# A change to a kernel

A Trainium2 kernel in Tile. Each change is traced through the code before it is run; then its result is given, and at the end why.

## The inputs

From the reference program:

~~~python
D_MODEL = 1024
BATCH = 1
SEQ = 256
DEPTH = 2
GRID_W = 64
CTX_LEN = 256
CONV_DIM = 256
CONV_GROUPS = 4
CONV_K = 3
POOL_DIM = 256
POOL_WINDOWS = (2, 4, 8, 16)
N_POOL = 4
POOL_GROUP_DIM = POOL_DIM // N_POOL
HEAD_DIM = 64
GQA_HEADS = 4
GQA_KV_HEADS = 2
GQA_DIM = GQA_HEADS * HEAD_DIM
GQA_SCALE = HEAD_DIM ** -0.5
MLA_HEADS = 4
MLA_NOPE_DIM = 64
MLA_ROPE_DIM = 32
MLA_QK_DIM = MLA_NOPE_DIM + MLA_ROPE_DIM
MLA_V_DIM = 64
MLA_Q_RANK = 256
MLA_KV_RANK = 128
MLA_DIM = MLA_HEADS * MLA_V_DIM
MLA_SCALE = MLA_QK_DIM ** -0.5
IN_LAYOUT = (("conv", 3 * CONV_DIM), ("pool", POOL_DIM), ("gqa_q", GQA_HEADS * HEAD_DIM),
             ("gqa_kv", 2 * GQA_KV_HEADS * HEAD_DIM), ("mla_q", MLA_Q_RANK), ("mla_kv", MLA_KV_RANK),
             ("mla_kr", MLA_ROPE_DIM))
D_IN = 3 * CONV_DIM + POOL_DIM + GQA_HEADS * HEAD_DIM + 2 * GQA_KV_HEADS * HEAD_DIM + MLA_Q_RANK + MLA_KV_RANK + MLA_ROPE_DIM
D_MIX = CONV_DIM + POOL_DIM + GQA_DIM + MLA_DIM
TOP_K = 2
~~~

The reference program's inputs, by name, type and shape:

~~~text
x: float32 [1, 256, 1024]
c: float32 [1, 1024]
ctx: float32 [1, 256, 1024]
c_ctx: float32 [1024]
w_mod: float32 [2, 1024, 6144]
b_mod: float32 [2, 6144]
norm1: float32 [2, 1024]
norm2: float32 [2, 1024]
w_in: float32 [2, 1024, 1952]
conv_w: float32 [2, 3, 256]
w_pool: float32 [2, 4, 64, 64]
pool_scale: float32 [2, 256]
gqa_q_norm: float32 [2, 64]
gqa_k_norm: float32 [2, 64]
mla_q_norm: float32 [2, 256]
mla_kv_norm: float32 [2, 128]
mla_w_uq: float32 [2, 256, 384]
mla_w_uk: float32 [2, 128, 256]
mla_w_uv: float32 [2, 128, 256]
mla_qk_q_norm: float32 [2, 96]
mla_qk_k_norm: float32 [2, 96]
w_out: float32 [2, 1024, 1024]
w_router: float32 [1024, 16]
b_router: float32 [16]
w_gate: float32 [2, 16, 1024, 1024]
w_up: float32 [2, 16, 1024, 1024]
w_down: float32 [2, 16, 1024, 1024]
~~~

## The kernel

This version passes the check below. Parts that the changes do not touch are left out, as marked.

~~~python
from contextlib import ExitStack
import numpy as np
import concourse.bass as bass
import concourse.tile as tile
from concourse import mybir
from concourse.bass import ds
from concourse._compat import with_exitstack
F32 = mybir.dt.float32
I32 = mybir.dt.int32
FR = mybir.dt.float32r
BF = mybir.dt.bfloat16
AF = mybir.ActivationFunctionType
ALU = mybir.AluOpType
AX = mybir.AxisListType
PSUM = bass.MemoryType.PSUM
ET = mybir.EngineType
D = 1024
EPS = 1e-6
GRID_W = 64
NE = 16
UNIT = 4096
NU = 11
BIG = 1e30
MAGIC = float(0x5F3759DF - 2 ** 31)
C_ID = 0
C_TRI = 128
C_IT = 256
C_GC, C_GS, C_MC, C_MS = 384, 448, 512, 544
C_RC = 576
C_E16 = 1088
C_E4 = 1104
C_II = 1108
C_AV = 1124
C_SW = 1132
C_PG = 1140
C_DT = 1144
C_W = 1400
def const_table():
    return np.stack([const_layer(0), const_layer(1)])
def const_layer(layer):
    c = np.zeros((128, C_W), np.float32)
    p = np.arange(128)
    c[:, C_ID:C_ID + 128] = np.eye(128, dtype=np.float32)
    c[:, C_TRI:C_TRI + 128] = (p[:, None] < p[None, :])
    c[:, C_IT:C_IT + 128] = -(p % (64 if layer else 32))[None, :]
    tok = np.arange(256)
    row = (tok // GRID_W).astype(np.float32)
    col = (tok % GRID_W).astype(np.float32)
    for rot, oc, os_ in ((64, C_GC, C_GS), (32, C_MC, C_MS)):
        n = rot // 4
        inv = np.power(np.float32(10000.0), -np.arange(n, dtype=np.float32) / np.float32(n)).astype(np.float32)
        ang = np.concatenate([row[:, None] * inv, col[:, None] * inv], axis=-1).astype(np.float32)
        for o, f in ((oc, np.cos), (os_, np.sin)):
            t = f(ang).astype(np.float32).reshape(2, 128, rot // 2)
            c[:, o:o + rot] = t.transpose(1, 0, 2).reshape(128, rot)
    t = np.arange(256)
    for ch in range(2):
        for half in range(2):
            w = (2, 4, 8, 16)[2 * ch + half]
            cnt = np.clip(t + w // 2, 0, 256) - np.clip(t - w // 2, 0, 256)
            c[64 * half:64 * half + 64, C_RC + 256 * ch:C_RC + 256 * ch + 256] = (1.0 / cnt)[None, :]
    c[:, C_E16:C_E16 + 16] = (16 - np.arange(16))[None, :]
    c[:, C_E4:C_E4 + 4] = (4 - np.arange(4))[None, :]
    c[:, C_II:C_II + 16] = (64 if layer else 32) * np.arange(16)[None, :]
    for i in range(4):
        for k in range(2):
            c[:, C_AV + 2 * i + k] = 128 * i + p + 1 if layer else 2 * (128 * i + p) + k + 1
    c[:, C_SW:C_SW + 6] = 1.0 / 64
    c[:, C_SW + 6] = 1.0 / 256
    c[:, C_SW + 7] = 1.0 / 128
    c[:, C_PG] = p // 32
    c[:, C_PG + 1] = p // 32 - 4
    if layer:
        c[:, C_DT:C_DT + 256] = 1 + np.arange(256)[None, :]
    else:
        c[:, C_DT:C_DT + 256] = 4096 + 128 * np.arange(256)[None, :] + (p - p // 32 + 4)[:, None]
    return c
ROLES = [
    dict(SM=0, PP=1, HT=2, HL=9, ZA=3, CV=4, CT=5, QQ=6, KK=7, A=(8, 4), B=(8, 10), O=(2, 10), BC=(4, 3),
         ring=[8, 9, 1, 7, 6, 4, 2, 10, 5, 3, 0]),
# ... lines 81 to 83 left out
DEPTH = 4
@with_exitstack
def dit_moe_kernel(ctx: ExitStack, tc, x, c, cctx_tok, c_ctx, w_mod, b_mod, norm1, norm2, w_in, conv_w, w_pool,
# ... lines 87 to 89 left out
    V, S, PE, G, SP = nc.vector, nc.scalar, nc.tensor, nc.gpsimd, nc.sync
    pool = ctx.enter_context(tc.tile_pool(name="main", bufs=1))
    dram = ctx.enter_context(tc.tile_pool(name="dram", bufs=1, space=bass.MemoryType.DRAM))
    psum = ctx.enter_context(tc.tile_pool(name="psum", bufs=1, space=PSUM))
    units = [pool.tile([128, UNIT], F32, name=f"u{i}", tag=f"u{i}") for i in range(NU)]
    x0 = pool.tile([128, 2, D], F32, name="x0")
    x1 = [pool.tile([128, D], F32, name=f"x{k + 2}", tag=f"x{k + 2}") for k in range(2)]
    gen = [0]
    def fresh(u, dt):
        gen[0] += 1
        units[u] = pool.tile([128, UNIT], dt, name=f"u{u}_{gen[0]}", tag=f"u{u}")
        return units[u]
    def fresh_x(k, dt):
        gen[0] += 1
        x1[k] = pool.tile([128, D], dt, name=f"x{k + 2}_{gen[0]}", tag=f"x{k + 2}")
        return x1[k]
    def X(i):
        return x0[:, i] if i < 2 else x1[i - 2]
    ident = pool.tile([128, 128], F32, name="ident")
    st = pool.tile([128, 64], F32, name="st")
    ab = pool.tile([128, 2, 2, 8], F32, name="ab")
    W = pool.tile([128, 3712], F32, name="W")
    wuq = W[:, 2688:3456].rearrange("p (k n) -> p k n", k=2)
    m_dram = dram.tile([2, 2, 6 * D], F32, name="m_dram")
    h2d = dram.tile([512 * 4, 256], F32, name="h2d")
    yd = dram.tile([4096 + 256 * 128, 256], F32, name="yd")
    hd = dram.tile([16 * 128, 256], F32, name="hd")
    def bank(tag="b", name="ps"):
        return psum.tile([128, 512], F32, name=name, tag=tag, bufs={"b": 2, "c": 2, "t": 2, "o": 1, "mod": 1}[tag])
    turn = [0]
    def bank2(name="ps"):
        turn[0] += 1
        return bank("bc"[turn[0] % 2], name=name)
    def bcast_row(src, n):
        return bass.AP(tensor=src.tensor, offset=src.offset, ap=[[0, 128], [1, n]])
    def rsqrt(y, v, hv, t):
        V.tensor_scalar(t.bitcast(I32), v.bitcast(I32), 1, None, op0=ALU.logical_shift_right)
        V.tensor_scalar(y.bitcast(I32), t.bitcast(I32), -1.0, MAGIC, op0=ALU.mult, op1=ALU.add)
        V.tensor_scalar(hv, v, 0.5, None, op0=ALU.mult)
        for _ in range(3):
            V.tensor_tensor(t, y, y, op=ALU.mult)
            V.tensor_tensor(t, t, hv, op=ALU.mult)
            V.scalar_tensor_tensor(y, t, 1.5, y, op0=ALU.subtract, op1=ALU.mult)
    def rsqrt1(y, v, hv, t):
        V.tensor_scalar(t.bitcast(I32), v.bitcast(I32), 1, None, op0=ALU.logical_shift_right)
        V.tensor_scalar(y.bitcast(I32), t.bitcast(I32), -1.0, MAGIC, op0=ALU.mult, op1=ALU.add)
        V.tensor_scalar(hv, v, 0.5, None, op0=ALU.mult)
        for _ in range(3):
            V.scalar_tensor_tensor(t, y, hv, y, op0=ALU.mult, op1=ALU.mult)
            V.scalar_tensor_tensor(y, t, 1.5, y, op0=ALU.subtract, op1=ALU.mult)
    def stats(i, n=1):
        return st[:, i:i + n]
    ctx.enter_context(tc.manual_schedule(engines={ET.SP}))
    big = []
    def big_load(dst, src):
        i = SP.dma_start(dst, src)
        if len(big) >= DEPTH:
            tc.add_manual_dep(i.ins, big[-DEPTH].ins.name,
                              mybir.DependencyInfo(mybir.DependencyClass.Sync, mybir.DependencyReason.DATA),
                              reason="bounded number of loads in flight")
        big.append(i)
    def cond(craw, sc):
        SP.dma_start(craw[:, 0], c.rearrange("o (p j) -> p (o j)", j=8))
        SP.dma_start(craw[:, 1], c_ctx.rearrange("(p j) -> p j", j=8))
        V.memset(sc, 0.0)
        for v in range(2):
            S.activation(sc[:, :, v], craw[:, v], AF.Silu)
        return sc
    def cond_at(a, b):
        return cond(W[:, a:a + 16].rearrange("p (v j) -> p v j", v=2), W[:, b:b + 256].rearrange("p (j m) -> p j m", j=8))
    sc0 = cond_at(3328, 3456)
    S.dma_start(ident, cst[0, :, C_ID:C_ID + 128])
    def mod_range(L, cc, stage, ureg, sc, after=None):
# ... lines 163 to 179 left out
        V.tensor_tensor(m, ps, m, op=ALU.add)
# ... lines 181 to 192 left out
    def mod_bc(dst, L, v, q):
        G.dma_start(dst, bcast_row(m_dram[L, v, 1024 * q:1024 * q + 1024], 1024))
    def layer_consts(L):
        R = ROLES[L]
        SM = units[R["SM"]]
        o = [C_W]
        def sm(n):
            a = SM[:, o[0]:o[0] + n]
            o[0] += n
            assert o[0] <= UNIT
            return a
        k = {}
        CS = k["CS"] = SM[:, 0:C_W]
# ... lines 206 to 240 left out
        CS, gg, gm, Cg, Sg, Cm, Sm = (K[n] for n in ("CS", "gg", "gm", "Cg", "Sg", "Cm", "Sm"))
# ... lines 242 to 257 left out
    def load_win(L, which, h):
        R = ROLES[L]
        wv = w_in[L].rearrange("(j p) n -> p j n", p=128)
        lo = (1024 if which == "A" else 0) + 512 * h
        n = min(512, 1952 - lo)
        t = units[R[which][h]][:, 0:8 * n].rearrange("p (j n) -> p j n", j=8)
        for q in range(2):
            big_load(t[:, 4 * q:4 * q + 4], wv[:, 4 * q:4 * q + 4, lo:lo + n])
        return t
    def attn_layer(L, K, win_a, mid, prefetch, combine):
        last = L == 1
        R = ROLES[L]
        strm = [0, 0, 1, 1]
        CS = K["CS"]
        nlat = 1 if last else 2
        NQ = 256 * nlat
# ... lines 274 to 277 left out
        XH = [W[:, 0:1024], W[:, 1024:2048]]
        order = [0, 1] if last else [1, 0]
        def split(h, l, src, eng):
            i = S.copy(h, src)
            eng.tensor_tensor(l, src, h.bitcast(F32), op=ALU.subtract)
            return i
        wring, slot = [], [0]
        def set_ring(ts):
            wring[:] = [t.rearrange("p (q n) -> p q n", q=2) for t in ts]
# ... lines 287 to 289 left out
        def follow(i, before):
            if before is not None:
                tc.add_manual_dep(i.ins, before.ins.name,
                                  mybir.DependencyInfo(mybir.DependencyClass.NoSync, mybir.DependencyReason.SCHED_ONLY),
                                  reason="the first stream goes ahead")
        def wslot(src):
            k = slot[0] % len(wring)
            slot[0] += 1
            n = int(np.prod(src.shape[1:]))
            h, l = (wring[k][:, q, 0:n] for q in range(2))
            if len(src.shape) == 3:
                h, l = (a_.rearrange("p (j n) -> p j n", j=src.shape[1]) for a_ in (h, l))
            i = split(h, l, src, V)
            if last and slot[0] <= 4:
                follow(i, combine.after)
            return h, l
# ... lines 306 to 333 left out
        if not last:
            set_ring([fresh_x(k, FR) for k in range(2)])
            early = [wslot(win_a[0][:, j, 0:512]) for j in range(2)]
            for j in range(8):
                for s in order:
                    o_ = raw[:, j, 256 * s:256 * s + 256]
                    A, B = ab[:, 1, s, j:j + 1], ab[:, 0, s, j:j + 1]
# ... lines 341 to 345 left out
        def mm3(ps, xh, xl, yh, yl, first, end):
            PE.matmul(ps, xh, yh, start=first, stop=False)
            PE.matmul(ps, xh, yl, start=False, stop=False)
            PE.matmul(ps, xl, yh, start=False, stop=end)
        if last:
            ZL = units[R["ZA"]][:, 0:2 * 928].rearrange("p (t n) -> p t n", t=2)
            ZC = units[R["ZA"]][:, 1856:1856 + 832].rearrange("p (t n) -> p t n", t=2)
        else:
            ZL = units[R["ZA"]][:, 0:4 * 928].rearrange("p (t n) -> p t n", t=4)
        def zp(s, a, b):
            if last and s == 1:
                lo = a - 256 if a < 512 else a - 512
                return ZC[:, 0:2, lo:lo + b - a]
            return ZL[:, 2 * s:2 * s + 2, a:b]
        def za(i, a, b):
            return zp(i // 2, a, b)[:, i % 2]
        QQ, KK = units[R["QQ"]], units[R["KK"]]
        QG = QQ[:, 0:2 * NQ].rearrange("p (k t) -> p k t", k=2)
        KG = QQ[:, 2 * NQ:2 * NQ + 512]
        QM = QQ[:, 2 * NQ + 512:6 * NQ + 512].rearrange("p (h t) -> p h t", h=4)
        if last:
            KM = QQ[:, 2048:4096].rearrange("p (h t) -> p h t", h=4)
            VM = units[R["ZA"]][:, 2688:3712].rearrange("p (t n) -> p t n", t=4)
        else:
            KM = KK[:, 0:2048].rearrange("p (h t) -> p h t", h=4)
            VM = KK[:, 2048:3072].rearrange("p (t n) -> p t n", t=4)
        PPu = units[R["PP"]]
        QKM = PPu[:, 0:1536].rearrange("p (t h d) -> p t h d", t=2, d=96)
        KM2 = PPu[:, 1536:3072].rearrange("p (t h d) -> p t h d", t=2, d=96)
        QN = PPu[:, 3072:3840].rearrange("p (t h d) -> p t h d", t=2, d=64)
        MT = W[:, 0:768].rearrange("p (k t c) -> p k t c", k=3, t=2)
        SQ = W[:, 768:1536].rearrange("p (t h d) -> p t h d", t=2, d=64)
# ... lines 378 to 380 left out
        def proj(tiles, seg, tags):
            kvonly = last and tiles[0] >= 2
            lo, hi = [(256, 512), (160, 416)][seg] if kvonly else [(0, 512), (0, 416)][seg]
            pss = [bank(t_) for t_ in tags]
            for j in range(8):
                wh, wl = early.pop(0) if early else wslot(win_a[seg][:, j, lo:hi])
                for i, ps in zip(tiles, pss):
                    ti = slice(128 * i, 128 * i + 128)
                    mm3(ps[:, 0:hi - lo], HTh[:, j, ti], HTl[:, j, ti], wh, wl, j == 0, j == 7)
            for i, ps in zip(tiles, pss):
                evac(i, seg, ps[:, 96:256] if kvonly and seg else ps)
# ... lines 392 to 532 left out
        TC = 256 * nlat
        ns = nlat
        CT = units[R["CT"]][:, 0:8 * TC].rearrange("p (k t) -> p k t", k=8)
        o = [8 * TC if last else 0]
        def cv(n):
            a = units[R["CV"]][:, o[0]:o[0] + n]
            o[0] += n
            return a
# ... lines 541 to 544 left out
        def sv(a):
            return a.rearrange("p (s t) -> p s t", s=ns)
# ... lines 547 to 549 left out
        def zt(ch):
            ps = bank("b")
            for jq in range(2):
                wh, wl = wslot(win_b[ch // 4][:, 4 * jq:4 * jq + 4, 128 * (ch % 4):128 * (ch % 4) + 128])
                for jj in range(4):
                    j = 4 * jq + jj
                    mm3(ps[:, 0:TC], wh[:, jj], wl[:, jj], HTh[:, j, 0:TC], HTl[:, j, 0:TC], j == 0, j == 7)
            return ps
        def v2(ps):
            return ps[:, 0:TC].rearrange("p (s t) -> p s t", s=ns)
# ... lines 560 to 595 left out
        for s0, nk in ([(0, 4)] if last else [(2, 2), (0, 4)]):
            NK = 128 * nk
            ksl = slice(128 * s0, 128 * s0 + NK)
            cq, ncq = pst[s0 // 2][:, 8], pst[s0 // 2][:, 9]
            for hp in range(4):
                po = bank("o", name="po")
                PTs = [PTb[(2 * hp + hh) % 4] for hh in range(2)]
                for hh in range(2):
                    h = 2 * hp + hh
                    pos = 2 * (h % 2) + h // 2 if h < 4 else h
                    for qt in range(2):
# ... lines 607 to 618 left out
                        P = Pb[n % 3][:, 0:NK]
# ... lines 620 to 643 left out
        if last:
            g1b, A2, B2 = [b0[:, 2048:3072]], [b0[:, 3072:4096]], [b1[:, C_W:C_W + 1024]]
        else:
            g1b, A2, B2 = ([b[:, 1024 * k:1024 * k + 1024] for b in (b1, b0)] for k in range(3))
# ... lines 648 to 658 left out
        lb = W[:, 3424:3456].rearrange("p (v e) -> p v e", e=16)
        plog = bank("mod", name="plog")
        for v in reversed(range(nv)):
            for c_ in range(2):
# ... lines 663 to 670 left out
        for n, i in enumerate(ts):
            if n == len(ts) - 1:
                hold = tc.manual_schedule(engines={ET.SP, ET.DVE})
                hold.__enter__()
            v = strm[i]
            h2 = H2[i % 2]
            for hh in range(2):
                ps = bank2()
                for k in range(8):
                    PE.matmul(ps, CT[:, k, 128 * i:128 * i + 128], wout[hh][:, k, :],
                              start=(k == 0), stop=(k == 7))
                if n == len(ts) - 1 and hh == 0:
                    prefetch(3)
                hs = slice(512 * hh, 512 * hh + 512)
# ... lines 685 to 699 left out
            def shift(before, i=i, h2=h2, rr=rr, v=v, n=n):
                V.scalar_tensor_tensor(h2, h2, rr, B2[v], op0=ALU.mult, op1=ALU.add)
                if not last:
                    S.dma_start(h2d[512 * i:512 * i + 512].rearrange("(p g) f -> p (g f)", g=4), h2)
            choose(n, lg[:, n], shift)
            if n == 1 and not last:
                prefetch(2)
        prefetch(4)
        r = finish(lambda: prefetch(5))
        hold.__exit__(None, None, None)
        return r
    def read_counts(cnt, most):
        return nc.values_load_multi_w_load_instructions(cnt[0:1, 0:NE + 1], min_val=0, max_val=most)[1]
    def router(L, K, ts, H2):
        NT = len(ts)
        SL = 64 if L else 32
        I = 128 * NT // SL
        I0 = 4
        CS = K["CS"]
        SM = units[ROLES[L]["SM"]]
        o = [2424 if L else C_W]
        def ru(*shape):
            n = int(np.prod(shape))
            a = SM[:, o[0]:o[0] + n]
            o[0] += n
            assert o[0] <= 3843
            if len(shape) == 1:
                return a
            nm = "abcd"[:len(shape)]
            return a.rearrange("p (%s) -> p %s" % (" ".join(nm), " ".join(nm)), **dict(zip(nm, shape)))
        tri, ones = ru(64).bitcast(BF), ru(64).bitcast(BF)
        ohb = ru(NT, 8).bitcast(BF)
        sums = ru(8).bitcast(BF)
        brh, s, sel, t16 = ru(16), ru(NT, 16), ru(NT, 16), ru(NT, 16)
        pr, gs, og, ms = ru(NT, 4, 6), ru(NT, 4), ru(NT, 4), ru(NT, 6)
        oh, ohv, pr2 = ru(2, NT, 16), ru(2, NT, 16), ru(2, NT, 16)
        pk, tt, nlo, hi = ru(2, NT), ru(2, NT), ru(2, NT), ru(2, NT)
        den, ohh = ru(NT), ru(NT, 2, I)
        e4, e16 = CS[:, C_E4:C_E4 + 4], CS[:, C_E16:C_E16 + 16]
        av = CS[:, C_AV:C_AV + 2 * 4].rearrange("p (t k) -> p k t", k=2)
        gwt = st[:, 32:32 + 2 * NT].rearrange("p (k t) -> p k t", k=2)
        if L:
# ... lines 742 to 744 left out
            OH = W[:, 3584:3616].rearrange("p (t e) -> p t e", e=16)
            pos1 = W[:, 3616:3648].rearrange("p (t e) -> p t e", e=16)
            keep = fresh_x(1, FR)
            iota1 = keep[:, 512:768]
            V.tensor_copy(iota1, CS[:, C_DT:C_DT + 256])
            XT = [W[:, 2048 + 512 * k:2560 + 512 * k].rearrange("p (i j t) -> p i j t", i=2, j=8) for k in range(2)]
            OHG = [keep[:, 768 + 128 * k:896 + 128 * k].rearrange("p (c s) -> p c s", c=2) for k in range(2)]
        else:
# ... lines 753 to 756 left out
            cf, key, cmax = ru(16), ru(16), ru(1)
        def select(e, pair, k):
            for c in range(2):
                V.tensor_scalar(OHG[k][:, c], iota1[:, 64 * pair:64 * pair + 64].bitcast(F32), pos1[:, c, e:e + 1],
                                OH[:, c, e:e + 1], op0=ALU.is_equal, op1=ALU.mult)
        def gather(k):
            pg = bank("mod", name="pg")
            for i in range(2):
                for c_ in range(2):
                    for g in range(4):
                        PE.matmul(pg[32 * g:32 * g + 32, 256 * i:256 * i + 256],
                                  OHG[k][:, c_, 32 * i:32 * i + 32].bitcast(F32), H2[c_][:, 256 * g:256 * g + 256],
                                  start=(c_ == 0), stop=(c_ == 1), tile_position=(0, 32 * g))
            return pg
        def spread(k, pg):
            for i in range(2):
                V.transpose(out=XT[k][:, i], in_=pg[:, 256 * i:256 * i + 256].rearrange("p (q j) -> p j q", j=8))
        MG = 1.5 * 2.0 ** 23 * SL
        V.memset(ones, 1.0)
        V.tensor_copy(tri, CS[:, C_TRI:C_TRI + 128])
        V.tensor_scalar(brh, K["br"], 0.5, None, op0=ALU.add)
        pb = bank("o", name="pb")[:, 0:128 if L else 64]
        cnt_i = st[:, 40:57].bitcast(I32)
        def first_max(src, wts, dst, tmp, n, k, op=ALU.is_equal):
            m, m2 = ms[:, n, 2 * k:2 * k + 1], ms[:, n, 2 * k + 1:2 * k + 2]
            V.tensor_reduce(m, src, axis=AX.X, op=ALU.max)
            V.scalar_tensor_tensor(tmp, src, m, wts, op0=ALU.is_equal, op1=ALU.mult)
            V.tensor_reduce(m2, tmp, axis=AX.X, op=ALU.max)
            V.tensor_scalar(dst, tmp, m2, None, op0=op)
        def choose(n, lg, shift):
# ... lines 787 to 801 left out
            for q, m in enumerate((tri, ones) if n == NT - 1 else (tri,)):
                if n:
                    PE.matmul(pp[:, 16 * q:16 * q + 16], ones, sums, start=True, stop=False)
                PE.matmul(pp[:, 16 * q:16 * q + 16], m, ohb[:, n], start=(n == 0), stop=True)
            if L:
                V.tensor_tensor(OH[:, n], oh[:, 0, n], oh[:, 1, n], op=ALU.add)
# ... lines 808 to 831 left out
            V.tensor_reduce(pk[:, :, n], pr2[:, :, n], axis=AX.X, op=ALU.add)
            V.tensor_scalar(tt[:, :, n], pk[:, :, n], 0.5 - SL // 2, MG, op0=ALU.add, op1=ALU.add)
            V.tensor_scalar(hi[:, :, n], tt[:, :, n], MG, None, op0=ALU.subtract)
            V.scalar_tensor_tensor(nlo[:, :, n], tt[:, :, n], MG, pk[:, :, n], op0=ALU.subtract, op1=ALU.subtract)
            V.tensor_tensor(ohh[:, n], CS[:, None, C_II:C_II + I].to_broadcast([128, 2, I]),
                            hi[:, :, n].unsqueeze(2).to_broadcast([128, 2, I]), op=ALU.is_equal)
            V.tensor_tensor(M1[n], CS[:, None, C_IT:C_IT + 128].to_broadcast([128, 2, 128]),
                            nlo[:, :, n].unsqueeze(2).to_broadcast([128, 2, 128]), op=ALU.is_equal)
            oi = ohh[:, n, :, 0:I0].unsqueeze(3).to_broadcast([128, 2, I0, 16])
            for w, src in enumerate((ohv, ohw) if L else (ohv,)):
                dst = M2[n][:, :, 64 * w:64 * w + 64]
                V.tensor_tensor(dst.rearrange("p k (i e) -> p k i e", e=16), oi,
                                src[:, :, n].unsqueeze(2).to_broadcast([128, 2, I0, 16]), op=ALU.mult)
            if L and n == NT - 1:
                spread(0, pg0)
            for k in range(2):
                PE.matmul(pb, M1[n][:, k], M2[n][:, k], start=(n == k == 0), stop=(n == NT - 1 and k == 1))
            if not L and n < NT - 1:
                gate_weights(n)
        def gate_weights(n):
            V.tensor_scalar(s[:, n], s[:, n], 0.5, 0.5, op0=ALU.mult, op1=ALU.add)
            V.tensor_tensor(pr2[:, :, n], oh[:, :, n], s[:, None, n].to_broadcast([128, 2, 16]), op=ALU.mult)
            V.tensor_reduce(gwt[:, :, n], pr2[:, :, n], axis=AX.X, op=ALU.add)
            V.tensor_tensor(den[:, n:n + 1], gwt[:, 0, n:n + 1], gwt[:, 1, n:n + 1], op=ALU.add)
            V.reciprocal(den[:, n:n + 1], den[:, n:n + 1])
            V.tensor_scalar(gwt[:, :, n], gwt[:, :, n], den[:, n:n + 1], None, op0=ALU.mult)
        def finish(full):
            if L:
                tvs = W[:, 3328:3456].rearrange("p (w n) -> p w n", w=2)
                V.tensor_copy(tvs, pb.rearrange("p (w n) -> p w n", w=2))
                full()
                return dict(read=lambda: read_counts(cnt_i, 256), tvs=tvs, keep=keep, XT=XT, select=select, gather=lambda k: spread(k, gather(k)))
            ig = W[:, 3328:3392].bitcast(I32)
            isx = W[:, 3392:3648].bitcast(I32)
            ti = tu[:, 2].bitcast(I32)
            def rows_in(dst, src, t):
                V.tensor_scalar(t, src, -1.0, 0.0, op0=ALU.add, op1=ALU.max)
                V.tensor_scalar(t, t, -2, None, op0=ALU.bitwise_and)
                V.tensor_scalar(dst, t, 2.0, CS[:, C_PG:C_PG + 1], op0=ALU.mult, op1=ALU.add)
            ig0 = W[:, 3664:3668].bitcast(I32)
            rows_in(ig0, pb[:, 0::16], ti[:, 0:4])
            V.tensor_copy(cnt_i[:, 16:17], cmax)
            pair = lambda a, b: a[:, None, :].to_broadcast([128, 16, 16]) if b else a.unsqueeze(2).to_broadcast([128, 16, 16])
            P, cmp = (W[:, a:a + 256].rearrange("p (q e) -> p q e", q=16) for a in (1536, 1792))
            rank, tot = W[:, 3668:3684], W[:, 3684:3700]
            eid = W[:, 3648:3664].bitcast(I32)
            V.tensor_tensor(cmp, pair(key, 1), pair(key, 0), op=ALU.is_gt)
            V.tensor_reduce(rank, cmp, axis=AX.X, op=ALU.add)
            V.tensor_scalar(rank, rank, float(SL), None, op0=ALU.mult)
            V.tensor_tensor(P, pair(CS[:, C_II:C_II + 16], 0), pair(rank, 1), op=ALU.is_equal)
            for src, dst, a, b in ((e16, eid, -1.0, 16.0), (cf, cnt_i[:, 0:16], 1.0, 0.0)):
                V.tensor_tensor(cmp, P, pair(src, 1), op=ALU.mult)
                V.tensor_reduce(tot, cmp, axis=AX.X, op=ALU.add)
                V.tensor_scalar(dst, tot, a, b, op0=ALU.mult, op1=ALU.add)
            order = nc.values_load_multi_w_load_instructions(
                eid[0:1, 0:16], engines=(ET.SP,), min_val=0, max_val=15,
                skip_runtime_bounds_check_because="a permutation of the experts")[1]
            pbs = tu[:, 1]
            for i in range(I0):
                V.tensor_tensor(cmp, P, pair(pb[:, 16 * i:16 * i + 16], 1), op=ALU.mult)
                V.tensor_reduce(pbs[:, 16 * i:16 * i + 16], cmp, axis=AX.X, op=ALU.add)
            rows_in(ig, pbs, ti)
            def rows(src, i0, i1, tv, tz):
                n = 16 * (i1 - i0)
                V.tensor_copy(tv, src)
                V.tensor_scalar(tz, tv, 0.0, None, op0=ALU.is_equal)
                V.tensor_tensor(tz, tz, CS[:, C_DT + 16 * i0:C_DT + 16 * i1], op=ALU.mult)
                V.tensor_scalar(tv, tv, 4.0, CS[:, C_PG + 1:C_PG + 2], op0=ALU.mult, op1=ALU.add)
                V.tensor_tensor(isx[:, 16 * i0:16 * i1], tv, tz, op=ALU.add)
            rows(pbs, 0, I0, tu[:, 0], tu[:, 2])
            gate_weights(NT - 1)
            pg = st[:, 24:25]
            V.tensor_copy(pg, CS[:, C_PG:C_PG + 1])
            most = nc.values_load_multi_w_load_instructions(cnt_i[0:1, NE:NE + 1], min_val=0, max_val=512)[1][0]
            with tc.If(most > 32 * I0):
                n = 16 * (I - I0)
                M2b = [W[:, a:a + 2 * n].rearrange("p (k i e) -> p k i e", k=2, e=16)
                       for a in (512, 2048, 2048 + 2 * n, 2048 + 4 * n)]
                for t in range(NT):
                    V.tensor_tensor(M2b[t], ohh[:, t, :, I0:I].unsqueeze(3).to_broadcast([128, 2, I - I0, 16]),
                                    ohv[:, :, t].unsqueeze(2).to_broadcast([128, 2, I - I0, 16]), op=ALU.mult)
                ps = bank("mod", name="ps")
                for t in range(NT):
                    for k in range(2):
                        PE.matmul(ps[:, 0:n], M1[t][:, k], M2b[t][:, k].rearrange("p i e -> p (i e)"),
                                  start=(t == k == 0), stop=(t == NT - 1 and k == 1))
                m1 = M1a.rearrange("p t k n -> p (t k n)")
                for i in range(I - I0):
                    V.tensor_tensor(cmp, P, pair(ps[:, 16 * i:16 * i + 16], 1), op=ALU.mult)
                    V.tensor_reduce(m1[:, 2 * n + 16 * i:2 * n + 16 * i + 16], cmp, axis=AX.X, op=ALU.add)
                rows(m1[:, 2 * n:3 * n], I0, I, m1[:, 0:n], m1[:, n:2 * n])
            read = lambda: nc.values_load_multi_w_load_instructions(cnt_i[0:1, 0:NE], min_val=0, max_val=512)[1]
            return dict(read=read, order=order, ig0=ig0, ig=ig, isx=isx, gwt=gwt, pg=pg, at={i: n for n, i in enumerate(ts)})
        return choose, finish
    class Ring:
        def __init__(self, L):
            self.L = L
            self.uo = ROLES[L]["ring"]
            self.W = {}
            self.n = 0
            self.order = None
        def to(self, n):
            while self.n < min(2 * n, 12 * NE):
                e, k = divmod(self.n, 12)
                nm, h = ("gu"[k % 2], k // 2) if k < 8 else ("d", k - 8)
                at = ds(self.order[e], 1) if self.order and e > 1 else slice(e, e + 1)
                src = dict(g=w_gate, u=w_up, d=w_down)[nm][self.L, at].rearrange("o (p j) n -> p (o j) n", j=8)[:, 2 * h:2 * h + 2, :]
                u, q = divmod(self.n % (2 * NU), 2)
                t = units[self.uo[u]].rearrange("p (q j n) -> p q j n", q=2, j=2)
                big_load(t[:, q], src)
                for jj in range(2):
                    self.W[e, nm, 2 * h + jj] = t[:, :, jj] if nm == "g" else t[:, q, jj]
                self.n += 1
    def keep_warm(tag, n):
        ps = bank(tag, name="warm")
        for _ in range(n):
            PE.matmul(ps[:, 0:128], ident, ident, start=True, stop=True)
    def gate_up(ring, e, xTs, pss, between=None, warm=None, lag=0):
        n = len(xTs)
        for _, k, j in sorted((j + lag * k, k, j) for k in range(n) for j in range(8)):
            if j == 6 and k == 0 and warm is not None:
                warm(6)
            w = ring.W[e, "g", j]
            for g in range(4):
                PE.matmul(pss[k][32 * g:32 * g + 32, :], xTs[k][:, j, :], w[:, :, 256 * g:256 * g + 256],
                          start=(j == 0), stop=(j == 7), tile_position=(0, 32 * g))
            if j == 3 and k == n - 1 and between is not None:
                between()
    def swiglu(ps, sg, hT):
        i = S.activation(sg, ps[:, 0:256], AF.Silu)
        V.tensor_tensor(sg, sg, ps[:, 256:512], op=ALU.mult)
        V.transpose(out=hT, in_=sg.rearrange("p (q j) -> p j q", j=8))
        return i
    def moe0(r, ring, tail, tables, late):
        order, ig0, ig, isx, gwt, pg, at = (r[n] for n in ("order", "ig0", "ig", "isx", "gwt", "pg", "at"))
        counts = []
        ring.order = order
        XG = [W[:, 256 * k:256 * k + 256] for k in range(4)]
        XT = [W[:, 1024 + 256 * k:1280 + 256 * k].rearrange("p (j t) -> p j t", j=8) for k in range(2)]
        HP = W[:, 1536:2048].rearrange("p (j t) -> p j t", j=8)
        HT = [HP[:, :, 0:32], HP[:, :, 32:64]]
# ... lines 973 to 975 left out
        SG = W[:, 3072:3328]
# ... lines 977 to 981 left out
        after = []
        def gather(src, ic, b):
            G.indirect_dma_start(out=XG[b], out_offset=None, in_=src,
                                 in_offset=bass.IndirectOffsetOnAxis(ap=ic, axis=0))
        def scatter(dst, ic, src):
            return G.indirect_dma_start(out=dst, out_offset=bass.IndirectOffsetOnAxis(ap=ic, axis=0), in_=src,
                                        in_offset=None)
        def tr(dst, src):
            V.transpose(out=dst, in_=src.rearrange("p (q j) -> p j q", j=8))
        def put(y, src, dst, ic):
            S.copy(y, src)
            G.memset(spacer, 0.0)
            i = scatter(dst, ic, y)
            for o_ in scat:
                tc.declare_no_dep(i.ins, o_.ins, reason="rows of other slots")
            scat.append(i)
        def down_x(e, hT, ic, tag, y=SG):
            pd = bank(tag, name="pd")
            for j in range(8):
                w = ring.W[e, "d", j]
                for g in range(4):
                    PE.matmul(pd[32 * g:32 * g + 32, 0:256], hT[:, j, :], w[:, 256 * g:256 * g + 256],
                              start=(j == 0), stop=(j == 7), tile_position=(0, 32 * g))
            put(y, pd[:, 0:256], yd, ic)
        def gi(i, e):
            return ig[:, 16 * i + e:16 * i + e + 1]
        def si(i, e):
            return isx[:, 16 * i + e:16 * i + e + 1]
        def rest_up(e):
            def body(it):
                V.tensor_scalar(it_[:, 1:2], it_[:, 0:1], 3, 2, op0=ALU.logical_shift_right, op1=ALU.logical_shift_left)
                V.tensor_scalar(it_[:, 2:3], it_[:, 1:2], 2044.0, pg, op0=ALU.min, op1=ALU.add)
                gather(h2d, it_[:, 2:3], 3)
                tr(XT[0], XG[3])
                ps = bank("o", name="psg")
                gate_up(ring, e, [XT[0]], [ps])
                S.activation(SG, ps[:, 0:256], AF.Silu)
                V.tensor_tensor(SG, SG, ps[:, 256:512], op=ALU.mult)
                G.dma_start(hd[ds(it * 128, 128), :], SG)
            return body
        def rest_down(e):
            def body(it):
                G.dma_start(SG, hd[ds(it * 128, 128), :])
                tr(XT[0], SG)
                down_x(e, XT[0], it_[:, 0:1], "o")
            return body
        def gu(e, ts, hs, tags):
            pss = [bank2("psg") if t_ is None else bank(t_, name="psg") for t_ in tags]
            gate_up(ring, e, [XT[t] for t in ts], pss, lag=2)
            for ps, h in zip(pss, hs):
                after[:] = [swiglu(ps, SGs[h], HT[h])]
        def fetch(e):
            for i in range(3):
                gather(h2d, gi(i, e) if e else ig0[:, i:i + 1], i)
        def spread():
            for i in range(3):
                tr(XT[i], XG[i])
        def dn(e, i, tag):
            down_x(e, HT[i], si(i, e), tag, Ys[i])
        def rest(e, f):
            with tc.For_i(4, (counts[e] + 31) // 32, 1) as it:
                V.tensor_copy(it_[:, 0:1], isx[:, ds(it * 16 + e, 1)])
                f(e)(it)
        fetch(0)
        spread()
        for e in range(NE):
            with tc.manual_schedule():
# ... lines 1049 to 1057 left out
                with tc.If(v > 64, **({"label": f"more{e}"} if e else {})) as cmp:
# ... lines 1059 to 1062 left out
                    with tc.If(v > 96, label=f"most{e}"):
                        tr(XT[0], XG[3])
                        gu(e, [0], [3], ["mod"])
                        with tc.If(v > 128):
                            rest(e, rest_up)
                            rest(e, rest_down)
                        dn(e, 3, "mod")
                    dn(e, 2, "o")
                with cmp.Else():
                    dn(e, 1, "t")
                if e + 1 < NE:
                    spread()
                else:
                    tables()
            ring.to(6 * e + 6 + NU)
            if e == NE - 2:
                tail()
        u7, u4, u1, u10 = (units[u] for u in (7, 4, 1, 10))
# ... lines 1081 to 1085 left out
        def loads(j):
            todo = {1: (0, 1, 2, 3), 3: (4,)}.get(j, ())
            for i in todo:
                if i == 4:
                    late()
                else:
                    SP.dma_start(Yt[i], yd[1024 * i:1024 * i + 1024].rearrange("(p k g) f -> p k (g f)", k=2, g=4))
        mod_range(1, 1, [units[0][:, 2048 * q:2048 * q + 2048] for q in range(2)], W[:, 2688:3200],
                  cond_at(2304, 2048), loads)
        def combine(i):
            t = tmp[i]
            S.activation(t, Yt[i][:, 0], AF.Copy, scale=gwt[:, 0, at[i]:at[i] + 1])
            V.scalar_tensor_tensor(t, Yt[i][:, 1], gwt[:, 1, at[i]:at[i] + 1], t, op0=ALU.mult, op1=ALU.add)
            V.tensor_tensor(t, t, g2b[i // 2], op=ALU.mult)
            V.tensor_tensor(X(i), X(i), t, op=ALU.add)
            return t
        combine.after = after[0]
        return combine
    def moe1(r, ring):
        tvs, keep, XT, select, gather = (r[n] for n in ("tvs", "keep", "XT", "select", "gather"))
        counts = []
        iota1 = keep[:, 512:768].bitcast(F32)
        OHT = [keep[:, 256 * k:256 * k + 256] for k in range(2)]
        yt = fresh_x(0, FR)
        Yh, Yl = yt[:, 0:512], yt[:, 512:1024]
        HT = [x0[:, 1, 512 * k:512 * k + 512].rearrange("p (j t) -> p j t", j=8) for k in range(2)]
        Yx = W[:, 2560:3072]
        SG = W[:, 3072:3328]
        g2b = x0[:, 0, 0:512]
        acc = [[bank2("acc") for h in range(2)] for c_ in range(2)]
        for c_ in range(2):
            for h in range(2):
                PE.matmul(acc[c_][h], ident, x0[:, c_, 512 * h:512 * h + 512], start=True, stop=False)
        for h in range(2):
            src = m_dram[1, 0, 5120 + 512 * h:5632 + 512 * h]
            SP.dma_start(g2b[64 * h:64 * h + 64], bass.AP(tensor=src.tensor, offset=src.offset, ap=[[0, 64], [1, 512]]))
        ring.to(NU)
        def gu(e, k, ts, between=None):
            pss = [bank("o" if k else "t", name="psg") for _ in ts]
            warm = (lambda n: keep_warm("mod", n)) if e + 1 == NE and not k and not ts[0] else None
            gate_up(ring, e, [XT[k][:, i] for i in ts], pss, between, warm)
            if warm is not None:
                warm(8)
            for ps, i in zip(pss, ts):
                swiglu(ps, SG, HT[k][:, :, 32 * i:32 * i + 32])
        def down(e, pair, k):
            c = slice(16 * pair + e, 16 * pair + e + 1)
            V.tensor_scalar(OHT[k], iota1, tvs[:, 0, c], None, op0=ALU.is_equal)
            pd = bank("o", name="pd")
            for j in range(8):
                w = ring.W[e, "d", j]
                for h in range(2):
                    PE.matmul(pd[64 * h:64 * h + 64, :], HT[k][:, j, :], w[:, 512 * h:512 * h + 512],
                              start=(j == 0), stop=(j == 7), tile_position=(0, 64 * h))
            V.scalar_tensor_tensor(Yx, pd, tvs[:, 1, c], g2b, op0=ALU.mult, op1=ALU.mult)
            if not k:
                S.copy(Yh, Yx)
                V.tensor_tensor(Yl, Yx, Yh.bitcast(F32), op=ALU.subtract)
        def combine(oht, ys, end=False):
            for y in ys:
                for c_ in range(2):
                    for h in range(2):
                        q = slice(64 * h, 64 * h + 64)
                        PE.matmul(acc[c_][h], oht[q, 128 * c_:128 * c_ + 128], y[q, :], start=False,
                                  stop=(end and y is ys[-1]))
        def more(v, pair, f, **label):
            with tc.If(v > 64 * pair, **label):
                f(pair)
                if pair < 3:
                    more(v, pair + 1, f)
        select(0, 1, 1)
        for e in range(NE):
            with tc.manual_schedule():
                def extra(pair):
                    if pair > 1:
                        select(e, pair, 1)
                    gather(1)
                    gu(e, 1, [0])
                    with tc.If(v > 64 * pair + 32):
                        gu(e, 1, [1])
                    down(e, pair, 1)
                    combine(OHT[1].bitcast(F32), [Yx])
                V.memset(HT[0][:, :, 32:64], 0.0)
                if e:
                    tc.mark_branch_hint_location(f"half{e}", counts[e] > 32, engines=[ET.PE])
                gu(e, 0, [0], (lambda: combine(OHT[0], [Yh, Yl])) if e else None)
                if not e:
                    counts.extend(r["read"]())
                v = counts[e]
                with tc.If(v > 32, **({"label": f"half{e}"} if e else {})):
                    tc.mark_branch_hint_location(f"pair{e}", v > 64, engines=[ET.PE])
                    gu(e, 0, [1])
                    more(v, 1, extra, label=f"pair{e}")
                if e + 1 < NE:
                    select(e + 1, 0, 0)
                    select(e + 1, 1, 1)
                    gather(0)
                down(e, 0, 0)
                if e + 1 == NE:
                    keep_warm("mod", 6)
                    combine(OHT[0], [Yh, Yl], True)
            ring.to(6 * e + 6 + NU)
        fu = units[ROLES[1]["ring"][0]]
        for c_ in range(2):
            for h in range(2):
                t = fu[:, 1024 * c_ + 512 * h:1024 * c_ + 512 * h + 512]
                (V.tensor_copy if h else S.copy)(t, acc[c_][h])
                S.dma_start(out[0, 128 * c_:128 * c_ + 128, 512 * h:512 * h + 512], t)
    MB = units[7][:, 3072:4096]
    def load_x(i):
        src = x[0, 128 * i:128 * i + 128, :] if i < 2 else cctx_tok[0, 128 * i - 256:128 * i - 128, :]
        SP.dma_start(X(i), src)
    def halves(*us):
        return [units[u][:, 2048 * q:2048 * q + 2048] for u in us for q in range(2)]
    V.memset(MB, 0.0)
    for i in (2, 3, 0, 1):
# ... lines 1202 to 1208 left out
    def mid0():
        st0[1] = load_win(0, "B", 1)
        mod_range(0, 1, halves(5), MB, sc0)
    def mid0b():
        st0[0] = load_win(0, "B", 0)
        mod_range(0, 2, halves(5), MB, sc0)
    def mid1():
        stage = [x0.rearrange("p a n -> p (a n)"), halves(5)[1]]
        for cc in (0, 2):
            mod_range(1, cc, stage, MB, sc0)
        return [st0[0], st0[1]]
    def load_out(L):
        R = ROLES[L]
        wo = []
        for h in range(2):
            t = units[R["O"][h]].rearrange("p (k n) -> p k n", k=8)
            big_load(t, w_out[L].rearrange("(k p) n -> p k n", p=128)[:, :, 512 * h:512 * h + 512])
            wo.append(t)
        return wo
    def mid2():
        wo = load_out(0)
        for i in (2, 3, 0, 1):
            load_x(i)
        return wo
    r0 = attn_layer(0, K0, A0, (mid0, mid0b, mid1, mid2), lambda n: ring0.to((2, 5, 6, 7, 10)[n]), lambda i: units[1][:, 0:1024])
    ring0.to(NU)
    st1 = {}
    def tail0():
        st1["K"] = layer_consts(1)
        st1["A"] = [load_win(1, "A", 0)]
    comb = moe0(r0, ring0, tail0, lambda: layer_tables(st1["K"]),
                lambda: st1["A"].append(load_win(1, "A", 1)))
    st1[1] = load_win(1, "B", 1)
    ring1 = Ring(1)
    def late_b():
        st1[0] = load_win(1, "B", 0)
    r1 = attn_layer(1, st1["K"], st1["A"], (lambda: None, late_b, lambda: [st1[0], st1[1]], lambda: load_out(1)),
                         lambda n: ring1.to((4, 7, 7, 8, 10, NU)[n]), comb)
    moe1(r1, ring1)
_INS = ['x', 'c', 'ctx', 'c_ctx', 'w_mod', 'b_mod', 'norm1', 'norm2', 'w_in', 'conv_w', 'w_pool', 'pool_scale',
        'gqa_q_norm', 'gqa_k_norm', 'mla_q_norm', 'mla_kv_norm', 'mla_w_uq', 'mla_w_uk', 'mla_w_uv',
        'mla_qk_q_norm', 'mla_qk_k_norm', 'w_out', 'w_router', 'b_router', 'w_gate', 'w_up', 'w_down']
_OUTS = [((1, 256, 1024), 'float32')]
def kernel(**inputs):
# ... lines 1253 to 1259 left out
    for name in _INS + ['cst']:
        a = const_table() if name == 'cst' else _np.ascontiguousarray(inputs[name])
        arrays[f"in_{name}_dram"] = a
        args.append(nc.dram_tensor(f"in_{name}_dram", a.shape, _mybir.dt.from_np(a.dtype), kind="ExternalInput").ap())
    for i, (shape, dtype) in enumerate(_OUTS):
        dt = _mybir.dt.from_np(_np.dtype(dtype))
        args.append(nc.dram_tensor(f"out_{i}_dram", shape, dt, kind="ExternalOutput").ap())
# ... lines 1267 to 1272 left out
~~~

## The check

Each version is built for the chip and then run in the instruction-level simulator with its race detector on. The run must end, and the outputs must be finite and agree with the reference within bounds. A version can fail by a data race, a semaphore race, a deadlock, NaN or inf, wrong values, a read of memory that it has not written, or a refusal by the build. The simulator fills memory that was never written with NaN and refuses most reads of bytes that still belong to an earlier tile. Tile gives a tile its slot at its first write; tiles of one tag take their slots in the order in which the code first writes them, while other ready work may be reordered; a deadlock over slots is found when the kernel is built. The race detector takes semaphore waits and drains, with what follows from them, as order. Queue order serves between TensorE's matmuls and transposes, except in the row-tile case below; on another engine it does not order a compute instruction's write after an earlier compute instruction's read, whatever the distance. It also counts as data races, when nothing orders them, two engines on one PSUM bank and 32-partition quadrant, reads included; two matmuls from different row tiles of one tiling mode into one bank and quadrant; and two Pool instructions in which different Q7 cores both read or both write the same 16 partitions, the cores being counted from each operand's start partition. A wait on an engine's compute instruction covers its earlier compute instructions. Most reads of SBUF or PSUM bytes last written under another tensor's name are refused, padding included.

## Change 1, to the kernel above

~~~diff
--- before.py
+++ after.py
@@ -34,7 +34,8 @@
 C_SW = 1132
 C_PG = 1140
 C_DT = 1144
-C_W = 1400
+C_RK = 1400
+C_W = 1416
 def const_table():
     return np.stack([const_layer(0), const_layer(1)])
 def const_layer(layer):
@@ -62,6 +63,8 @@
     c[:, C_E16:C_E16 + 16] = (16 - np.arange(16))[None, :]
     c[:, C_E4:C_E4 + 4] = (4 - np.arange(4))[None, :]
     c[:, C_II:C_II + 16] = (64 if layer else 32) * np.arange(16)[None, :]
+    q = np.arange(16)
+    c[:, C_RK:C_RK + 16] = np.where(q < 2, q, np.where(q % 2 == 0, 1 + q // 2, 16 - q // 2))[None, :]
     for i in range(4):
         for k in range(2):
             c[:, C_AV + 2 * i + k] = 128 * i + p + 1 if layer else 2 * (128 * i + p) + k + 1
@@ -717,7 +720,7 @@
         I0 = 4
         CS = K["CS"]
         SM = units[ROLES[L]["SM"]]
-        o = [2424 if L else C_W]
+        o = [C_W + 1024 if L else C_W]
         def ru(*shape):
             n = int(np.prod(shape))
             a = SM[:, o[0]:o[0] + n]
@@ -877,8 +880,7 @@
             eid = W[:, 3648:3664].bitcast(I32)
             V.tensor_tensor(cmp, pair(key, 1), pair(key, 0), op=ALU.is_gt)
             V.tensor_reduce(rank, cmp, axis=AX.X, op=ALU.add)
-            V.tensor_scalar(rank, rank, float(SL), None, op0=ALU.mult)
-            V.tensor_tensor(P, pair(CS[:, C_II:C_II + 16], 0), pair(rank, 1), op=ALU.is_equal)
+            V.tensor_tensor(P, pair(CS[:, C_RK:C_RK + 16], 0), pair(rank, 1), op=ALU.is_equal)
             for src, dst, a, b in ((e16, eid, -1.0, 16.0), (cf, cnt_i[:, 0:16], 1.0, 0.0)):
                 V.tensor_tensor(cmp, P, pair(src, 1), op=ALU.mult)
                 V.tensor_reduce(tot, cmp, axis=AX.X, op=ALU.add)
@@ -1138,7 +1140,7 @@
                     PE.matmul(pd[64 * h:64 * h + 64, :], HT[k][:, j, :], w[:, 512 * h:512 * h + 512],
                               start=(j == 0), stop=(j == 7), tile_position=(0, 64 * h))
             V.scalar_tensor_tensor(Yx, pd, tvs[:, 1, c], g2b, op0=ALU.mult, op1=ALU.mult)
-            if not k:
+            if not k and e + 1 < NE:
                 S.copy(Yh, Yx)
                 V.tensor_tensor(Yl, Yx, Yh.bitcast(F32), op=ALU.subtract)
         def combine(oht, ys, end=False):
@@ -1167,23 +1169,26 @@
                     combine(OHT[1].bitcast(F32), [Yx])
                 V.memset(HT[0][:, :, 32:64], 0.0)
                 if e:
-                    tc.mark_branch_hint_location(f"half{e}", counts[e] > 32, engines=[ET.PE])
-                gu(e, 0, [0], (lambda: combine(OHT[0], [Yh, Yl])) if e else None)
+                    tc.mark_branch_hint_location(f"half{e}", counts[e] > (64 if e + 1 == NE else 32), engines=[ET.PE])
+                gu(e, 0, [0, 1] if e + 1 == NE else [0], (lambda: combine(OHT[0], [Yh, Yl])) if e else None)
                 if not e:
                     counts.extend(r["read"]())
                 v = counts[e]
-                with tc.If(v > 32, **({"label": f"half{e}"} if e else {})):
-                    tc.mark_branch_hint_location(f"pair{e}", v > 64, engines=[ET.PE])
-                    gu(e, 0, [1])
-                    more(v, 1, extra, label=f"pair{e}")
+                if e + 1 == NE:
+                    more(v, 1, extra, label=f"half{e}")
+                else:
+                    with tc.If(v > 32, **({"label": f"half{e}"} if e else {})):
+                        tc.mark_branch_hint_location(f"pair{e}", v > 64, engines=[ET.PE])
+                        gu(e, 0, [1])
+                        more(v, 1, extra, label=f"pair{e}")
                 if e + 1 < NE:
                     select(e + 1, 0, 0)
                     select(e + 1, 1, 1)
                     gather(0)
                 down(e, 0, 0)
                 if e + 1 == NE:
-                    keep_warm("mod", 6)
-                    combine(OHT[0], [Yh, Yl], True)
+                    keep_warm("mod", 2)
+                    combine(OHT[0].bitcast(F32), [Yx], True)
             ring.to(6 * e + 6 + NU)
         fu = units[ROLES[1]["ring"][0]]
         for c_ in range(2):
~~~

### Trace

1. Hunks in order.
 - `C_RK = 1400`, `C_W = 1416`: 16 more constant columns.
 - `const_layer`: fills columns 1400:1416.
 - `router`: `o` starts at `C_W + 1024` (2440, was 2424) for layer 1, and at 1416 (was 1400) for layer 0.
 - `finish`: the scaling of `rank` goes; `P` compares `C_RK` with `rank`.
 - `down` in moe1: the `Yh`/`Yl` split is skipped for expert 15.
 - Expert loop: expert 15 does both 32-row halves in one `gu`, using two "t" banks. Its If becomes `more(..., label="half15")`, with the hint at 64. `keep_warm` drops to 2, and the last combine uses `Yx` and `OHT[0]` as F32.

2. Does anyone write columns 1400:1416 before `P` reads them? `const_table()` feeds `cst` with `a.shape`, so the DRAM tensor is [2,128,1416]. `CS = SM[:, 0:C_W]` covers the new columns under the same tile. The statement that loads `CS` is in the omitted part of layer_consts and is not guessed at. The local `q` in `const_layer` collides with nothing printed.

3. Is there space inside the SM unit? Layer 1's old 2424 equals 1400+1024, just past `B2 = b1[:, C_W:C_W + 1024]`. Now B2 is 1416:2440 and the router starts at 2440, so they still abut. Printed layer 0 allocations, with NT=4 and I=16:
 - 64+64+32+8 = 168
 - 16+64+64+64 = 208
 - 96+16+16+24 = 152
 - 3·128 = 384
 - 4·8 = 32
 - 4+128 = 132
 - cf, key, cmax = 33

 That is 1109, so 1416+1109 = 2525 before the omitted allocations. Layer 1's printed part is 566, giving 3006. Both are far under 3843, but the full total cannot be formed, nor can the `sm` total against 4096. Growth is 16 columns (64 bytes) in an already allocated unit, so the pool does not grow. Both limits are asserted, so an overflow there would be a refusal by the build.

4. Is the `C_RK` row a permutation? q=0→0, 1→1, 2→2, 3→15, 4→3, 5→14, 6→4, 7→13, 8→5, 9→12, 10→6, 11→11, 12→7, 13→10, 14→8, 15→9. All of 0..15 appear once.

5. Do the units agree after the scaling is removed? Formerly `32*q` met `rank*32`; now an integer 0..15 meets the raw count from `tensor_reduce(rank, cmp)`. Both are exact in fp32. `pair(...,0)` varies along q and `pair(rank,1)` along e, so `P[q,e]=1` where expert e has rank RK[q]. `eid`, `cnt_i`, `pbs` and the overflow rows all multiply by the same `P`, so ids, counts and index columns move together. `rank` at W[3668:3684] has no other printed reader.

6. The ring loads experts 0 and 1 by number: `if self.order and e > 1 else slice(e, e + 1)`. `ig0` likewise comes from expert 0's own column. RK keeps q=0 and q=1 at ranks 0 and 1, so whatever `key` did to put these two first still holds. From e=2 the load uses `order[e]`, which the new `eid` supplies.

7. Does moe0 need descending counts? Its printed branches are `v > 64`, `v > 96`, `v > 128`, and `For_i(4, (counts[e]+31)//32)`, each driven by that slot's own count. The large-count block tests the maximum (`cmax`) and not a slot. The instruction stream is the same for every order; only the taken branches change. The omitted lines 1049 to 1057 are not guessed at.

8. Expert 15 in moe1: is `XT[0][:, 1]` ready? At e=14, `select(15,0,0)` fills 64 slot columns. `gather(0)` then runs `for i in range(2)`, and `spread` transposes both halves. If expert 15 has 32 tokens or fewer, slots 32..63 match no `pos1` of a token whose `OH` is 1, so OHG is 0 there, XT is 0, and silu(0)·0 = 0. The half is finite zero, matching the memset it overwrites. Both HT writes are on V, through one tile that Tile tracks.

9. PSUM: `pss` is two tiles of tag "t", which has bufs 2. Order is (j,k): j=0 k=0 writes the first tile, then k=1 the second. Older "t" tiles from e=14 are freed by swiglus earlier in code, which depend on nothing later, so no slot cycle forms. `warm(6)` at j=6 and `warm(8)` afterwards take "mod", whose last reader is `spread` at e=14. "o" is untouched by `gu` with k=0. All matmuls of one `pss` tile use the full rows and four column groups, so different row tiles do not share a bank.

10. The callback fires at `j == 3 and k == n - 1`: with n=2 that is once, at k=1. It combines expert 14's `Yh, Yl`, which `down(14,0,0)` still writes because 15 < 16. The second swiglu reuses `SG` after the first has been transposed; Tile orders that through the tracked tile, as with every shared `SG` use.

11. Hints: `half15` is marked with `counts[15] > 64`, and `more` opens `tc.If(v > 64, label="half15")`. Name and condition agree. `pair15` loses both its hint and its If, so no label dangles.

12. Last combine: could `Yx` be overwritten before PE reads it? `Yx` is W[2560:3072], the same columns as `XT[1]`. For expert 15 the `extra` calls, which write XT[1], all precede `down(15,0,0)`. After it, V writes Yx, PE reads it, and nothing writes again. If `extra` ran, PE's reads of Yx precede V's rewrite in the same tile, a WAR that Tile tracks.

13. Is the F32 form legal? `OHT[0].bitcast(F32)` holds 0/1 and `Yx` is F32; `extra` issues this same pair of operand types. Output is 512 fp32, one bank. For `acc[c_][h]` the row half is always h, so no bank sees both 64-row tiles. `y is ys[-1]` holds for the single Yx, so `stop` is set, and start stays False with the bits set by the ident seed. One fp32 product replaces the high and low parts: the same sum, no less precise. The reduced `keep_warm` changes only timing.

14. Weighing: no printed line shows a fault. The riskiest new access is PE reading `Yx`, closed by `down(15,0,0)` being its last writer, after every `extra`. Next is `XT[0][:, 1]` read unconditionally, closed by `for i in range(2)` in gather and spread. The residual doubt is the omitted allocation and constant-load lines. The forecast is a pass.

Verdict before the run: it passes the check (chance of passing: 86 in 100).

### Result

The version passed the check. It also gave the right result on a Trainium2 chip.

## Why change 1 passed

A near version produced NaN or inf:

~~~text
NonfiniteError: yd_83 has 20480 nan elements, 7.8125%
~~~

From that version to this one:

~~~diff
--- before.py
+++ after.py
@@ -65,5 +65,5 @@
     c[:, C_II:C_II + 16] = (64 if layer else 32) * np.arange(16)[None, :]
     q = np.arange(16)
-    c[:, C_RK:C_RK + 16] = np.where(q < 2, q, np.where(q % 2 == 0, 1 + q // 2, 17 - q // 2))[None, :]
+    c[:, C_RK:C_RK + 16] = np.where(q < 2, q, np.where(q % 2 == 0, 1 + q // 2, 16 - q // 2))[None, :]
     for i in range(4):
         for k in range(2):
@@ -721,5 +721,5 @@
         CS = K["CS"]
         SM = units[ROLES[L]["SM"]]
-        o = [2424 if L else C_W]
+        o = [C_W + 1024 if L else C_W]
         def ru(*shape):
             n = int(np.prod(shape))
~~~

The riskiest edit is the processing order: `P` now matches raw ranks against `C_RK`, so that row must name each of 0..15 exactly once. With `16 - q // 2` the odd slots 3, 5, ..., 15 take 15, 14, ..., 9, the even slots 2..14 take 2..8, and 0 and 1 stay in place. Every expert therefore has one slot, and `eid`, `cnt_i` and `pbs` all come from the same `P`.

The near version had `17 - q // 2`: the odd slots took 16 down to 10. No rank equals 16, so slot 3 had an all-zero row in `P`: count 0, `eid` 16 and no tokens. Rank 9 matched no slot, so that expert was never run and its rows of `yd` were never scattered. `loads` then read them through `yd[1024 * i:1024 * i + 1024]`.

The message fits: 20480 / 0.078125 = 262144 = 1024 · 256, one such load, and 20480 / 256 = 80 rows, or 20 token-expert pairs at four rows each. The message names `yd_83` only; the missing expert follows from the code. The deciding rule also comes from the code: a one-to-one map from slots to ranks. The NaN comes from the simulator's fill of unwritten memory.

The trace in hindsight. The forecast was right. Step 4 decided it by listing all sixteen values and finding each of 0..15 once; step 5 added that ranks and row share a unit, and step 6 that slots 0 and 1 stay on ranks 0 and 1. The recounted sums hold: 1109 and 2525 for layer 0, 566 and 3006 for layer 1. Step 2 rested on the left-out load of `CS`, step 3 on left-out allocations, step 7 on part of the expert loop, and step 8 on the left-out filling of `pos1`. The pass settles those doubts for the tested inputs, and the separate chip run gave the right result.

To carry over. When a change replaces a sort order with a table of ranks, write out every entry and check that it is a permutation, since a skipped rank leaves one expert's output rows unwritten.
